# A change to a kernel

A Trainium2 kernel in raw Bass. Each change is traced through the code before it is run; then its result is given, and at the end why.

## The inputs

From the reference program:

~~~python
D_MODEL = 1024
BATCH = 1
SEQ = 256
DEPTH = 1
DEC_BATCH = 1
DEC_SEQ = 1024
PAST_LEN = 512
GRID_W = 64
HEAD_DIM = 64
ATTN_SCALE = HEAD_DIM ** -0.5
EPS = 1e-6
NA_HEADS = 8
NA_WIDTH = NA_HEADS * HEAD_DIM
NA_KH = 8
NA_KW = 16
NA_QCB = 16
NA_KCB = 32
NA_NCB = GRID_W // NA_QCB
WA_Q_HEADS = 8
WA_KV_HEADS = 2
WA_GROUP = WA_Q_HEADS // WA_KV_HEADS
WA_WIDTH = WA_Q_HEADS * HEAD_DIM
WA_KV_WIDTH = WA_KV_HEADS * HEAD_DIM
WINDOW = 128
WA_BLOCK = 128
ROPE_HALF = HEAD_DIM // 2
ROPE_BASE = 10000.0
IN_SPLITS = (NA_WIDTH, NA_WIDTH, NA_WIDTH, NA_WIDTH,
             WA_WIDTH, WA_KV_WIDTH, WA_KV_WIDTH, WA_WIDTH,
             D_MODEL, D_MODEL)
D_IN = 4 * NA_WIDTH + 2 * WA_WIDTH + 2 * WA_KV_WIDTH + 2 * D_MODEL
kernel_name = "hybrid_natten_swa_diffusion_step"
_drawn_inputs = setup_inputs
def setup_inputs(seed: int = 0) -> dict:
    key = jax.random.key(seed)
    ks = jax.random.split(key, 20)
    f32 = jnp.float32
    nrm = lambda k, shp, s: jax.random.normal(k, shp, f32) * s
    return {
        "x_prompt": nrm(ks[0], (BATCH, SEQ, D_MODEL), 1.0),
        "x_sample": nrm(ks[1], (DEC_BATCH, DEC_SEQ, D_MODEL), 1.0),
        "cache_a_k": nrm(ks[2], (DEC_BATCH, DEPTH, PAST_LEN, NA_HEADS, HEAD_DIM), 1.0),
        "cache_a_v": nrm(ks[3], (DEC_BATCH, DEPTH, PAST_LEN, NA_HEADS, HEAD_DIM), 1.0),
        "cache_b_k": nrm(ks[4], (DEC_BATCH, DEPTH, PAST_LEN, WA_KV_HEADS, HEAD_DIM), 1.0),
        "cache_b_v": nrm(ks[5], (DEC_BATCH, DEPTH, PAST_LEN, WA_KV_HEADS, HEAD_DIM), 1.0),
        "c": nrm(ks[6], (DEC_BATCH, D_MODEL), 1.0),
        "c_ctx": nrm(ks[7], (D_MODEL,), 1.0),
        "w_ada": nrm(ks[8], (DEPTH, D_MODEL, 3 * D_MODEL), D_MODEL ** -0.5),
        "b_ada": nrm(ks[9], (DEPTH, 3 * D_MODEL), 0.02),
        "w_in": nrm(ks[10], (DEPTH, D_MODEL, D_IN), D_MODEL ** -0.5),
        "rpb_a": nrm(ks[11], (DEPTH, NA_HEADS, 2 * NA_KH - 1, 2 * NA_KW - 1), 0.1),
        "sink_b": nrm(ks[12], (DEPTH, WA_Q_HEADS), 0.5),
        "w_br_a": nrm(ks[13], (DEPTH, NA_WIDTH, D_MODEL), NA_WIDTH ** -0.5),
        "w_br_b": nrm(ks[14], (DEPTH, WA_WIDTH, D_MODEL), WA_WIDTH ** -0.5),
        "w_out": nrm(ks[15], (DEPTH, D_MODEL, D_MODEL), D_MODEL ** -0.5),
        "final_norm_g": 1.0 + nrm(ks[16], (D_MODEL,), 0.02),
    }
def setup_inputs(seed=0):
    import zlib
    import numpy as np
    out = dict(_drawn_inputs(seed))
    spreads = {}
    factors = {'cache_a_k': 3.364,
     'cache_a_v': 3.015,
     'cache_b_k': 3.808,
     'cache_b_v': 3.406,
     'rpb_a': 64.0,
     'sink_b': 28.856,
     'final_norm_g': 8.197}
    for name, (base, spread) in spreads.items():
        noise = np.random.default_rng([zlib.crc32(name.encode()), seed]).standard_normal(out[name].shape)
        drawn = base * np.exp(spread * noise) if base else spread * noise
        out[name] = __import__('jax').numpy.asarray(drawn.astype(out[name].dtype))
    for name, factor in factors.items():
        out[name] = (out[name] * factor).astype(out[name].dtype)
    return out
~~~

## The kernel

This version passes the check below. Parts that the changes do not touch are left out, as marked.

~~~python
from contextlib import ExitStack
import numpy as np
import concourse.bass as bass
from concourse import mybir
F32 = mybir.dt.float32
F32R = mybir.dt.float32r
ALU = mybir.AluOpType
ACT = mybir.ActivationFunctionType
AX = mybir.AxisListType
P = 128
D = 1024
KD = D // P
LAT, PROMPT = 1024, 256
TOK = LAT + PROMPT
# ... lines 15 to 17 left out
ROWS = LAT // GRID_W
NA_HEADS, NA_KH, NA_KW = 8, 8, 16
CB = 8
CW = GRID_W // CB
# ... lines 22 to 28 left out
EPS = 1e-6
QSCALE = -(HD ** -0.5)
# ... lines 31 to 38 left out
NU = len(UNITS)
ENDS = [3, 6, 10]
# ... lines 41 to 45 left out
def split_mm(eng, out, lhs, rhs, n_k):
    for k in range(n_k):
        for i, (a, b) in enumerate(((0, 0), (0, 1), (1, 0))):
            mm = eng.matmul(out, lhs(a, k), rhs(b, k), start=(k == 0 and i == 0), stop=(k == n_k - 1 and i == 2))
    return mm
def front(nc, io, block, left, right, right_later, ident, scol, hm, wv, wkb, wt, wraw, craw, w_in, w_hi, w_lo):
    def sem(name):
        return nc.alloc_semaphore(name=name)
    ccol, bcol, modf, ss, rms, rstd, epsc = left["ccol"], left["bcol"], left["modf"], left["ss"], left["rms"], left["rstd"], left["epsc"]
# ... lines 55 to 68 left out
    HW = VH * HD // 2
# ... lines 70 to 78 left out
    ENDS = [7, 6]
# ... lines 80 to 83 left out
        sem(n) for n in ("silu_done", "scl_done", "mod_hi", "mod_lo", "ada_used", "mod_mm", "mod_row", "mod_col", "mod_ready"))
    sq_done, rms_done, rstd_done, xn_done, xt_done = (
        sem(n) for n in ("sq_done", "rms_done", "rstd_done", "xn_done", "xt_done"))
    h_done, hi_done, lo_done, wv_hi, wv_lo, wk_hi, wk_lo = (
        sem(n) for n in ("h_done", "hi_done", "lo_done", "wv_hi", "wv_lo", "wk_hi", "wk_lo"))
    k_mm, k_raw, k_swp, k_cos, k_sin, k_rot, k_hi, k_lo, k_copy = (
        sem(n) for n in ("k_mm", "k_raw", "k_swp", "k_cos", "k_sin", "k_rot", "k_hi", "k_lo", "k_copy"))
    mm_done, v_hi, v_lo, v_copy, out_done = (sem(n) for n in ("v_mm", "v_hi", "v_lo", "v_copy", "out_done"))
    v_out = [sem(f"v_out{i}") for i in range(4)]
    wg_in = [sem(f"wg_in{i}") for i in range(2)]
    g_acc, g_mm, g_row = (sem(n) for n in ("g_acc", "g_mm", "g_row"))
# ... lines 95 to 120 left out
    def _(sp):
# ... lines 122 to 125 left out
        def load_ada(half, k):
# ... lines 127 to 129 left out
            sp.dma_start(ring(n), io["w_ada"][k * P:(k + 1) * P, half * D:(half + 1) * D]).then_inc(ring_in[n % RING], 16)
# ... lines 131 to 139 left out
        def load_gate(kg):
            if kg >= 2:
                sp.wait_ge(g_acc, 2 * (kg - 1))
            sp.dma_start(wgate(kg)[:, :], io["w_ada"][kg * P:(kg + 1) * P, 2 * D:3 * D]).then_inc(wg_in[kg % 2], 16)
# ... lines 144 to 174 left out
        sp.wait_ge(sq_done, XG[0][1])
# ... lines 176 to 214 left out
    def _(pool):
        pool.memset(scol[:, :, 2:4], 0.0).then_inc(const_set, 1)
        pool.memset(epsc[:, :], EPS).then_inc(const_set, 1)
# ... lines 218 to 222 left out
    def _(pe):
        def modulation(half, k):
            n = (SHIFT, SCALE)[half] + k
            end = k == ENDS[half]
            if (half, k) in SPLIT:
                j = SPLIT.index((half, k))
                pe.wait_ge(mod_lo, j + 1)
                for c in range(2):
                    for part in range(2):
                        mm = pe.matmul(v_ps[0:4, 2 * half + c, :], scl[:, k, :], mod_part(j, part)[:, c * 512:(c + 1) * 512],
                                       start=False, stop=(end and part == 1))
                    if end:
                        mm.then_inc(mod_mm, 1)
            else:
                ring_wait(pe, n)
                for c in range(2):
                    mm = pe.matmul(v_ps[0:4, 2 * half + c, :], scol[:, k, :], ring(n)[:, c * 512:(c + 1) * 512],
                                   start=(k == 0), stop=False)
            if not end:
                mm.then_inc(ada_used, 1)
        def columns(half):
            if half == 1:
                pe.wait_ge(mod_ready, 2)
            for b in range(KD):
# ... lines 247 to 249 left out
                mm = pe.transpose(mod_ps[:, 4 * blk:4 * blk + 4], modrow[:, b // 4, (b % 4) * P:(b % 4 + 1) * P],
                                  ident[0:4, 0:4])
            mm.then_inc(mod_col, 1)
        def transposed(i):
# ... lines 254 to 257 left out
            for t in range(XG[g][1]):
                mm = pe.transpose(t_ps[:, i % 2, t * P:(t + 1) * P], x(g)[:, t, k * P:(k + 1) * P], ident[:, :])
            mm.then_inc(xt_done, 1)
        def keys_chunk(g, k):
            t0, n = tokens(g)
            pe.wait_ge(lo_done, g * KD + k + 1)
            for i, (a, b) in enumerate(((0, 0), (0, 1), (1, 0))):
                mm = pe.matmul(k_ps[:, 0:n], wkb[:, a, k * P:(k + 1) * P], hm[:, b, k, t0:t0 + n],
                               start=(k == 0 and i == 0), stop=(k == KD - 1 and i == 2))
            if k == KD - 1:
                mm.then_inc(k_mm, 1)
        def value_unit(u):
            t, n = UNITS_V[u]
            pe.wait_ge(lo_done, KD * (1 if t < 4 else 2 if t < 8 else 3))
            if u == 0:
                for m, (k0, nk) in enumerate(VK):
                    pe.wait_ge(wv_lo, m + 1)
                    for k in range(k0, k0 + nk):
                        for i, (a, b) in enumerate(((0, 0), (0, 1), (1, 0))):
                            mm = pe.matmul(v_ps[:, 0, 0:HW], hm[:, a, k, 0:P], wv[:, b, k, 0:HW],
                                           start=(k == 0 and i == 0), stop=(k == KD - 1 and i == 2))
                mm.then_inc(mm_done, 1)
# ... lines 280 to 286 left out
        def gate_sum():
# ... lines 288 to 290 left out
            for c in range(2):
                for s in range(2):
                    mm = pe.matmul(t_ps[0:2, c, :], pick[:, 2 * s:2 * s + 2], gacc[:, s, c * 512:(c + 1) * 512],
                                   start=(s == 0), stop=(s == 1))
            mm.then_inc(g_mm, 1)
# ... lines 296 to 337 left out
    def _(act):
        def square(g, t):
# ... lines 340 to 342 left out
            if n > 0 and g > 0:
                act.wait_ge(sq_done, n)
            act.activation(x1[:, t, :] if g == 0 else junk[:, :], x(g)[:, t, :], ACT.Square, accum_out=ss[:, n:n + 1]).then_inc(sq_done, 1)
        def root(g):
            t0, n = XG[g]
            act.wait_ge(sq_done, t0 + n)
            act.activation(rms[:, t0:t0 + n], ss[:, t0:t0 + n], ACT.Sqrt, bias=epsc[:, 0:1], scale=1.0 / D
                           ).then_inc(rms_done, 1)
        def values_high(m):
            ring_wait(act, VALUES + m)
            act.activation(values_split(m, 0), values_raw(m), ACT.Copy).then_inc(wv_hi, 1)
        def modulate(i):
# ... lines 355 to 359 left out
            act.activation(h32[:, i % 2, 0:n], t_ps[:, i % 2, 0:n], ACT.Identity,
                           bias=modf[:, k, stream:stream + 1], scale=modf[:, KD + k, stream:stream + 1]
                           ).then_inc(h_done, 1)
        def keys(g):
# ... lines 364 to 371 left out
            act.activation((rot if g == 2 else raw)[:, 0:n], k_ps[:, 0:n], ACT.Copy).then_inc(k_raw, 1)
        def value(u):
# ... lines 374 to 377 left out
            if t >= 8:
                act.activation(vout[:, t - 8, n * HW:(n + 1) * HW], v_ps[:, u % 4, 0:HW], ACT.Copy).then_inc(v_copy, 1)
# ... lines 380 to 388 left out
        def mod_high(j):
            half, k = SPLIT[j]
            ring_wait(act, (SHIFT, SCALE)[half] + k)
            act.activation(mod_part(j, 0), ring((SHIFT, SCALE)[half] + k), ACT.Copy).then_inc(mod_hi, 1)
# ... lines 393 to 404 left out
        act.activation(wkb[:, 0, :], ring(KEYS), ACT.Copy).then_inc(wk_hi, 1)
# ... lines 406 to 408 left out
        act.activation(modrow[:, 0, :], v_ps[0:4, 2, :], ACT.Copy).then_inc(mod_row, 1)
# ... lines 410 to 441 left out
    def _(dve):
        def normalise(g):
            t0, n = XG[g]
            dve.wait_ge(rms_done, g + 1)
            dve.reciprocal(rstd[:, t0:t0 + n], rms[:, t0:t0 + n]).then_inc(rstd_done, 1)
# ... lines 447 to 469 left out
        def keys(g):
            t0, n = tokens(g)
            dve.wait_ge(k_raw, g + 1)
            if g < 2:
                dve.wait_ge(table_in, 32)
                dve.tensor_tensor(rot[:, :], raw[:, :], cos[:, t0:t0 + n], ALU.mult).then_inc(k_cos, 1)
                dve.stream_shuffle(swp[:, :], raw[:, :], SWAP16).then_inc(k_swp, 1)
                dve.wait_ge(k_swp, g + 1)
                dve.tensor_tensor(swp[:, :], swp[:, :], sin[:, t0:t0 + n], ALU.mult).then_inc(k_sin, 1)
                dve.wait_ge(k_sin, g + 1)
                dve.wait_ge(k_cos, g + 1)
                dve.tensor_tensor(rot[:, :], rot[:, :], swp[:, :], ALU.add).then_inc(k_rot, 1)
# ... lines 482 to 501 left out
        def gate_product(kg):
            dve.wait_ge(wg_in[kg % 2], 16 * (kg // 2 + 1))
            for s in range(2):
# ... lines 505 to 508 left out
                else:
                    dve.wait_ge(g_acc, 2 * (kg - 1) + s + 1)
                    dve.scalar_tensor_tensor(out=gacc[:, s, :], in0=wgate(kg)[:, :], scalar=scol[:, kg, s:s + 1],
                                             in1=gacc[:, s, :], op0=ALU.mult, op1=ALU.add).then_inc(g_acc, 1)
        mods = mod_ps[:, 0:8 * KD].rearrange("p (b s) -> p b s", s=4)
        bias = bcol[:, :].rearrange("p (b o) -> p b o", o=1)
# ... lines 515 to 524 left out
        for t in range(2, XG[0][1]):
            dve.tensor_tensor_reduce(x1[:, t, :], x0[:, t, :], x0[:, t, :], 1.0, 0.0, ALU.mult, ALU.add, ss[:, t:t + 1]
                                     ).then_inc(sq_done, 1)
# ... lines 528 to 538 left out
        dve.tensor_tensor(modf[:, 0:KD, :], modf[:, 0:KD, :], mods[:, 0:KD, 2:4], ALU.add).then_inc(mod_ready, 1)
# ... lines 540 to 548 left out
        dve.tensor_tensor(modf[:, KD:, :], modf[:, KD:, :], mods[:, KD:, 2:4], ALU.add).then_inc(mod_ready, 1)
# ... lines 550 to 577 left out
        for c in range(2):
            dve.tensor_tensor(grow[:, c * 512:(c + 1) * 512], t_ps[0:2, c, :], brow[c], ALU.add).then_inc(g_row, 1)
# ... lines 580 to 582 left out
def pairs(nc, io, block, hm, ident, wt, wraw, craw, w_in, w_hi, w_lo, tiles, own, counts, earlier_stage, branch, f=None):
    A = branch == "a"
    def sem(name):
        return nc.alloc_semaphore(name=f"{name}_{branch}")
# ... lines 587 to 609 left out
    NG = PROJ * 3
# ... lines 611 to 625 left out
    proj_done, xa, xd, x_used = sem("proj_done"), sem("xa"), sem("xd"), sem("x_used")
    vw_in, m1_done, o_out = sem("vw_in"), sem("m1_done"), sem("o_out")
    if A:
        comb_in = [sem("comb_in0"), sem("comb_in1")]
        ko_done, ko_out, q2_zero = (sem(n) for n in ("ko_done", "ko_out", "q2_zero"))
        stored, v_lo = earlier_stage
    else:
        const_in, band_in, kk_in, m3_done, esk_done, den_done = (
            sem(n) for n in ("const_in", "band_in", "kk_in", "m3_done", "esk_done", "den_done"))
        r_raw, r_swp, r_cos, r_sin, r_rot, nsk_done = (
            sem(n) for n in ("r_raw", "r_swp", "r_cos", "r_sin", "r_rot", "nsk_done"))
# ... lines 637 to 662 left out
        both = s_ps[:, 2 * t:2 * t + 2, :].rearrange("p a b -> p (a b)")
# ... lines 664 to 693 left out
    def _(sp):
# ... lines 695 to 700 left out
        def body(p, last):
# ... lines 702 to 720 left out
            def load_bias(h):
                sp.wait_ge(m_done, pb * 2 * STEPS)
                sp.dma_start(comb[:, h, :], io["bias"][2 * p + h]).then_inc(comb_in[h], 16)
# ... lines 724 to 773 left out
    def _(pe):
        def body(p, last):
            pb = p + base
            pe.wait_ge(exp_done, pb * 2 * STEPS)
            def project(n):
# ... lines 779 to 785 left out
                mm = split_mm(pe, s_ps[:, bank, 0:tn], lambda a, k: tile(i, a, k),
                              lambda b, k: hm[:, b, k, t0:t0 + tn], KD)
                mm.then_inc(proj_done, 1)
            def unit(u):
# ... lines 790 to 796 left out
                mm = split_mm(pe, d_ps[:, 0:n], lambda a, k: tile(i, a, k), lambda b, k: hm[:, b, k, t0:t0 + n], KD)
                mm.then_inc(d_done, 1)
            def score(s, t, out, rhs, head=None):
# ... lines 800 to 805 left out
                cols = lambda ap: ap[..., q0:q0 + P]
                pe.matmul(out, cols(q1[:, h, :]), rhs(h, slice(0, P)), start=True, stop=False)
                return pe.matmul(out, cols(q2[:, h, :]), rhs(h, slice(0, P)), start=False, stop=True)
            def scores(s):
# ... lines 810 to 824 left out
                for t in range(2):
                    if s == 0:
                        for head in range(2):
                            mm = score(s, t, prompt_scores(t, head), lambda h, r: kk[r, h, LAT:TOK], head)
# ... lines 829 to 831 left out
                    mm = score(s, t, near_bank(s, t), lambda h, r: kk[r, h, near])
                mm.then_inc(s_done, 1)
            def transposes(s, c):
# ... lines 835 to 839 left out
                for b, (kb, t) in enumerate(chunk_blocks(s)[c]):
                    mm = pe.transpose(t_ps[:, n % 2, b * P:(b + 1) * P], probs_block(s, t, kb), ident[:, :])
                mm.then_inc(t_done, 1)
            def weighted(s, half):
# ... lines 844 to 864 left out
                for n, (v, b0, c0, nb) in enumerate(work):
                    for part in range(2):
                        mm = pe.matmul(o_ps[:, c0 * P:(c0 + nb) * P], v, pt[:, part, b0 * P:(b0 + nb) * P],
# ... lines 868 to 871 left out
                mm.then_inc(pvb_done if half else pva_done, 1)
# ... lines 873 to 897 left out
    def _(act):
# ... lines 899 to 903 left out
        def body(p, last):
            pb = p + base
            def split_keys():
                act.wait_ge(craw_in, (loads(p) + 1) * 32)
                for h in range(2):
                    r0 = HD * h
                    act.activation(kc[r0:r0 + HD, h, :], craw[r0:r0 + HD, 0:PAST], ACT.Copy,
                                   scale=QSCALE if A else 1.0).then_inc(ckh, 1)
            def split_values():
                act.activation(vc[:, :, :, 0:HD],
                               craw[:, PAST:PAST + 4 * CH * HD].rearrange("p (b h c) -> p b h c", h=CH, c=HD),
                               ACT.Copy).then_inc(cvh, 1)
            def projected(n):
# ... lines 917 to 920 left out
                if A and n < 3:
                    sign = -1.0 if g == 2 else 1.0
                    act.activation(by_column(q1[0:HD, 0, :], g), rows(bank[0:HD, :], g), ACT.Copy, scale=sign).then_inc(xa, 1)
                    act.wait_ge(xd, p * 9 + 2 * n + 1)
                    act.activation(by_column(q1[0:HD, 1, :], g), rows(bank[HD:P, :], g), ACT.Copy, scale=sign).then_inc(xa, 1)
                elif A:
                    act.activation(by_column(kk[0:HD, 0, :], g), rows(bank[0:HD, :], g), ACT.Copy).then_inc(xa, 1)
                else:
# ... lines 929 to 932 left out
                    act.activation((rot if g == 2 else raw)[:, 0:tn], bank, ACT.Copy, scale=QSCALE).then_inc(r_raw, 1)
# ... lines 934 to 942 left out
            def high(s, chunks):
                for c in chunks:
                    n = chunk0[s] + c
                    cols = len(chunk_blocks(s)[c]) * P
# ... lines 947 to 953 left out
            def exps(s):
                for t in range(2):
                    n = pb * 2 * STEPS + 2 * s + t + 1
                    act.wait_ge(m_done, n)
                    if t == 0:
                        act.wait_ge(t_done, chunk_base(p) + (chunk0[s - 1] + min(2, chunks[s - 1]) if s > 0 else 0))
                        act.wait_ge(r_done, pb * STEPS + s)
                    if s == 0:
                        for h in range(2):
                            c = 2 * t + h
                            ex = act.activation(prompt_probs(t, h), prompt_scores(t, h), ACT.Exp, bias=mx[:, c:c + 1],
                                                scale=-1.0, accum_out=den[:, c:c + 1])
                            if h == 1:
                                ex.then_inc(exp_done, 1)
                            if not A:
                                es = act.activation(esk[:, c:c + 1], nsk[:, h:h + 1], ACT.Exp, bias=mx[:, c:c + 1],
                                                    scale=-1.0)
# ... lines 971 to 973 left out
                    act.activation(probs_run(s, t), scores_run(s, t), ACT.Exp, bias=mx[:, t:t + 1], scale=-1.0,
                                   accum_out=den[:, t:t + 1]).then_inc(exp_done, 1)
# ... lines 976 to 982 left out
            def gate(u):
# ... lines 984 to 988 left out
                act.activation(gst[:, u % 2, 0:n], d_ps[:, 0:n], ACT.Copy).then_inc(g_done, 1)
            def tile_high(n):
                i = SPLITS[n][0] if not (last and n == 3) else 2
                act.wait_ge(w_in, (p * TILES + BEFORE + n + 1) * 16)
                if A:
                    sem, value = [(proj_done, p * NG + 3), (proj_done, p * NG + 6), (d_done, pb * NU + ENDS[0]),
                                  (d_done, pb * NU + ENDS[1]), (d_done, pb * NU + ENDS[2])][n]
                else:
                    sem, value = [(d_done, pb * NU), (proj_done, p * NG + 3), (d_done, pb * NU + ENDS[0]),
                                  (d_done, pb * NU + ENDS[1 if last else 2])][n]
                act.wait_ge(sem, value)
# ... lines 1000 to 1005 left out
            def low_half(s):
# ... lines 1007 to 1011 left out
                cols = 4 * P if s == 0 else 2 * P
                if A and s == 0:
                    act.wait_ge(ko_out, (p + 1) * 16)
                act.activation(otmp[0:HD, 0:cols], o_ps[HD:P, 0:cols], ACT.Copy).then_inc(ot_done, 1)
# ... lines 1016 to 1070 left out
    def _(dve):
# ... lines 1072 to 1074 left out
        else:
            dve.wait_ge(sink_in, 16)
            dve.tensor_scalar(nsink[:, :], sink[:, :], -1.0, None, ALU.mult).then_inc(nsk_done, 1)
            dve.wait_ge(nsk_done, 1)
        def body(p, last):
# ... lines 1080 to 1082 left out
            def split_keys():
                for h in range(2):
                    r0, r1 = HD * h, HD * (1 - h)
                    dve.wait_ge(ckh, loads(p) * 2 + h + 1)
                    dve.scalar_tensor_tensor(out=kc[r1:r1 + HD, h, :], in0=craw[r0:r0 + HD, 0:PAST],
                                             scalar=QSCALE if A else 1.0, in1=kc[r0:r0 + HD, h, :].bitcast(F32),
                                             op0=ALU.mult, op1=ALU.subtract).then_inc(c_split, 1)
# ... lines 1090 to 1094 left out
            def projected(n):
# ... lines 1096 to 1100 left out
                if A and n < 3 and g == 2:
                    dve.tensor_scalar(q1[HD:P, 1, tok], bank[HD:P, :], -1.0, None, ALU.mult).then_inc(xd, 1)
                    dve.wait_ge(xa, p * 9 + 2 * n + 1)
                    dve.tensor_scalar(q1[HD:P, 0, tok], bank[0:HD, :], -1.0, None, ALU.mult).then_inc(xd, 1)
# ... lines 1105 to 1123 left out
                elif A:
# ... lines 1125 to 1127 left out
                    if g == 2:
                        dve.wait_ge(ko_out, p * 16)
                        dve.tensor_scalar(kout[:, :], bank, 1.0 / KEY_SCALE, None, ALU.mult).then_inc(ko_done, 1)
# ... lines 1131 to 1135 left out
                else:
                    dve.wait_ge(r_raw, p * 3 + n + 1)
                    if g < 2:
                        dve.wait_ge(const_in, 32)
                        dve.wait_ge(x_used, p * NG + n)
                        dve.tensor_tensor(rot[:, :], raw[:, :], cos[:, tok], ALU.mult).then_inc(r_cos, 1)
                        dve.stream_shuffle(swp[:, :], raw[:, :], SWAP16).then_inc(r_swp, 1)
                        dve.wait_ge(r_swp, p * 2 + g + 1)
                        dve.tensor_tensor(swp[:, :], swp[:, :], sin[:, tok], ALU.mult).then_inc(r_sin, 1)
                        dve.wait_ge(r_sin, p * 2 + g + 1)
                        dve.wait_ge(r_cos, p * 2 + g + 1)
                        dve.tensor_tensor(rot[:, :], rot[:, :], swp[:, :], ALU.add).then_inc(r_rot, 1)
# ... lines 1148 to 1156 left out
            def low(s, chunks):
                for c in chunks:
                    n = chunk0[s] + c
                    cols = len(chunk_blocks(s)[c]) * P
                    dve.wait_ge(hi_done, chunk_base(p) + n + 1)
                    dve.tensor_tensor(pt[:, 1, c * 512:c * 512 + cols], t_ps[:, n % 2, 0:cols],
                                      pt[:, 0, c * 512:c * 512 + cols].bitcast(F32), ALU.subtract).then_inc(lo_done, 1)
# ... lines 1164 to 1203 left out
            def normalise(s):
# ... lines 1205 to 1208 left out
                if A:
                    dve.reciprocal(rden[:, 0:n], den[:, 0:n]).then_inc(r_done, 1)
                else:
                    dve.wait_ge(esk_done, p * 2 * STEPS + 2 * s + 2)
                    dve.tensor_tensor(den2[:, 0:n], den[:, 0:n], esk[:, 0:n], ALU.add).then_inc(den_done, 1)
                    dve.wait_ge(den_done, p * STEPS + s + 1)
                    dve.reciprocal(rden[:, 0:n], den2[:, 0:n]).then_inc(r_done, 1)
                dve.wait_ge(r_done, pb * STEPS + s + 1)
# ... lines 1217 to 1240 left out
            def add_halves(s):
# ... lines 1242 to 1251 left out
                elif A:
                    h, j = (s - 1) // 4, (s - 1) % 4
                    dst = grid(ost[HD * h:HD * h + HD, :], 0, ROWS, 2 * CW * j, 2 * CW).rearrange("p r (t c) -> p t r c", t=2)
                    dve.tensor_tensor(dst, o_ps[0:HD, 0:2 * P].rearrange("p (t r c) -> p t r c", t=2, c=CW),
                                      otmp[0:HD, 0:2 * P].rearrange("p (t r c) -> p t r c", t=2, c=CW), ALU.add
                                      ).then_inc(o_done, 1)
                else:
                    for t in range(2):
                        last = dve.tensor_tensor(ost[HD * t:HD * t + HD, (s - 1) * P:s * P],
                                                 o_ps[0:HD, t * P:(t + 1) * P], otmp[0:HD, t * P:(t + 1) * P], ALU.add)
# ... lines 1262 to 1300 left out
CT = 256
PIECES = 4
GSLOTS = 4
CHUNKS_ = TOK // CT
WT = 2 * KD
def weight(f, m, part):
    return f["wb"][m][:, part, :] if m < KD else f["wo"][m - KD][:, part, :]
# ... lines 1308 to 1312 left out
def tile_high_f(act, f, m):
    act.wait_ge(f["w_in"][(m - 2) % 4], ((m - 2) // 4 + 1) * 16)
    act.activation(weight(f, m, 0), weight_raw(f, m), ACT.Copy).then_inc(f["w_hi"], 1)
# ... lines 1316 to 1319 left out
def load_first(sp, f, io, n):
    for which, d in enumerate(("gates_d", "o_d")):
        sp.dma_start(f["oz0"][:, n, which, :, :], io[d][2 * n:2 * n + 2, :, 0:CT].rearrange("b p t -> p b t")
# ... lines 1323 to 1326 left out
def first_gated(dve, f, n):
    oz0, og = f["oz0"], f["og"]
    dve.wait_ge(f["silu_done"], n + 1)
    dve.tensor_tensor(oz0[:, n, 1, :, :], oz0[:, n, 1, :, :], oz0[:, n, 0, :, :], ALU.mult).then_inc(f["og_prod"], 1)
# ... lines 1331 to 1335 left out
def finish_tables(nc, own):
    def sem(name):
        return nc.alloc_semaphore(name=f"{name}_f")
    f = dict(own)
    f["w_in"] = [sem(f"w_in{s}") for s in range(4)]
    f["first_in"] = [sem(f"first_in{n}") for n in range(PIECES)]
    for n in ("w_hi", "w_lo", "silu_done", "og_prod", "og_hi", "og_lo"):
        f[n] = sem(n)
    return f
def finish(nc, io, block, f, counts, w_lo, o_out_a, ko_out, o_out, x_used):
    def sem(name):
        return nc.alloc_semaphore(name=f"{name}_f")
    og, oz, oz0, gt, tp, mg, x, y, gate, gain = (
        f[n] for n in ("og", "oz", "oz0", "gt", "tp", "mg", "x", "y", "gate", "gain"))
    ss, rms, rstd, epsc = (f[n] for n in ("ss", "rms", "rstd", "epsc"))
    b_ps, y_ps, wb, wo = f["b_ps"], f["y_ps"], f["wb"], f["wo"]
# ... lines 1352 to 1355 left out
    g_out = [counts["g_out0"], counts["g_out1"]]
    oz_in = f["first_in"][0:2]
    gt_in = [sem(f"gt_in{s}") for s in range(GSLOTS)]
    sig_done, b_prod, summed, mg_hi, mg_lo = (sem(n) for n in ("sig", "b_prod", "summed", "mg_hi", "mg_lo"))
    b_done = [sem("b_done0"), sem("b_done1")]
    x_in, y_out = [sem("x_in0"), sem("x_in1")], [sem("y_out0"), sem("y_out1")]
    gate_in, gain_in, eps_set = sem("gate_in"), sem("gain_in"), sem("eps_set")
    y_mm, gated, res, sq_done, rms_done, r_done, y_done = (
        sem(n) for n in ("y_mm", "gated", "res", "sq", "rms", "r", "y"))
# ... lines 1365 to 1370 stand in the diff
            body(i, False, False)
        body(CHUNKS_ - 1, False, True)
    @block.sync
    def _(sp):
        def load_w(m):
            if m >= 6:
                wait_split(sp, f, m - 4)
            src = io["w_br"][m] if m < KD else io["w_out"][:, m - KD, :]
            sp.dma_start(weight_raw(f, m), src).then_inc(w_in[(m - 2) % 4], 16)
        def load_oz(i, n):
            tok = bass.ds(i * CT, CT)
# ... lines 1382 to 1384 left out
            for which in range(2):
                sp.dma_start(oz[:, n % 2, which, :, :], srcs[which]).then_inc(oz_in[n % 2], 16)
        def load_gt(i, j):
            src = io["gates_d"][8:24, :, bass.ds(i * CT, CT)].rearrange("(w j) p t -> j p w t", w=2)[j]
# ... lines 1389 to 1411 left out
        def body(i, first, last):
# ... lines 1413 to 1417 left out
            if first:
                load_w(WT - 1)
                sp.dma_start(gain[:, :], io["gain"].to_broadcast([P, D])).then_inc(gain_in, 16)
# ... lines 1421 to 1423 left out
            for e in range(2):
                src = io["x"][bass.ds(i * CT + e * P, P), :]
                if first:
                    wait_split(sp, f, WT - 2 + e)
                else:
                    sp.wait_ge(sq_done, i * 2 + e - 1)
                sp.dma_start(x[:, e, :], src).then_inc(x_in[e], 16)
            stream = io["gate_d"][bass.ds(i // (LAT // CT), 1), :].to_broadcast([P, D])
            if not first:
                sp.wait_ge(gated, i * 4)
            sp.dma_start(gate[:, :], stream).then_inc(gate_in, 16)
            if not last:
                load_oz(i + 1, 2)
                load_oz(i + 1, 3)
                for j in range(GSLOTS):
                    load_gt(i + 1, j)
# ... lines 1440 to 1450 stand in the diff
            act.wait_ge(oz_in[n % 2], ((i - 1) * (PIECES // 2) + n // 2 + 2) * 32)
            act.activation(oz[:, n % 2, 1, :, :], oz[:, n % 2, 1, :, :], ACT.Silu).then_inc(silu_done, 1)
        def sigmoid(i, j):
            g = gt[(j + 2) % GSLOTS]
            act.wait_ge(gt_in[j % GSLOTS], (i * (KD // GSLOTS) + j // GSLOTS + 1) * 16)
            act.activation(g[:, :, :], g[:, :, :], ACT.Sigmoid).then_inc(sig_done, 1)
        def root(i, e):
            act.wait_ge(res, i * 4 + 2 * e + 2)
            act.activation(x[:, e, :], y[:, e, :], ACT.Square, accum_out=ss[:, e:e + 1]).then_inc(sq_done, 1)
            act.wait_ge(sq_done, i * 2 + e + 1)
            act.activation(rms[:, e:e + 1], ss[:, e:e + 1], ACT.Sqrt, bias=epsc[:, 0:1], scale=1.0 / D
                           ).then_inc(rms_done, 1)
        act.wait_ge(eps_set, 1)
        def body(i, first, last):
            sigmoid(i, 0)
            sigmoid(i, 1)
            if not first:
                for e in range(2):
                    root(i - 1, e)
            for j in range(KD):
                if 0 < j < KD - 1:
                    sigmoid(i, j + 1)
                if first:
                    for m in EXTRA[j]:
                        tile_high_f(act, f, m)
                act.wait_ge(summed, i * KD + j + 1)
                act.activation(mg[:, 0, j, :], tp[:, j % 2, 0, :], ACT.Copy).then_inc(mg_hi, 1)
            if not last:
# ... lines 1479 to 1486 stand in the diff
        def og_low(i, n):
            pool.wait_ge(og_hi, i * PIECES + n + 1)
            pool.tensor_tensor(og[:, n, 1, :, :], oz[:, n % 2, 0, :, :], og[:, n, 0, :, :].bitcast(F32), ALU.subtract
                               ).then_inc(og_lo, 1)
        pool.memset(epsc[:, 0:1], EPS).then_inc(eps_set, 1)
        def body(i, first, last):
            for j in range(KD):
                pool.wait_ge(b_prod, (i * KD + j) * 2 + 2)
                pool.tensor_tensor(tp[:, j % 2, 0, :], tp[:, j % 2, 0, :], tp[:, j % 2, 1, :], ALU.add
                                   ).then_inc(summed, 1)
                pool.wait_ge(mg_hi, i * KD + j + 1)
                pool.tensor_tensor(mg[:, 1, j, :], tp[:, j % 2, 0, :], mg[:, 0, j, :].bitcast(F32), ALU.subtract
# ... lines 1499 to 1504 left out
    def _(pe):
        pe.wait_ge(exp_done, ALL * 2 * STEPS)
        def body(i, first, last):
            def branch(j, br):
# ... lines 1509 to 1516 left out
                split_mm(pe, b_ps[:, j % 2, br, 0:CT],
                         lambda a, k: wb[j][:, a, (4 * br + k) * P:(4 * br + k + 1) * P],
                         lambda b, k: og[:, 2 * br + k // 2, b, k % 2, :], 4).then_inc(b_done[br], 1)
            for j0 in range(0, KD, 2):
                if first and j0 == 0:
                    for br in range(2):
                        branch(0, br)
                        branch(1, br)
                    continue
                for j in range(j0, j0 + 2):
                    for br in range(2):
                        branch(j, br)
            if first:
# ... lines 1530 to 1539 stand in the diff
            for e in range(2):
                if first:
                    for k in range(KD):
                        pe.wait_ge(mg_lo, i * KD + k + 1)
                        wait_split(pe, f, KD + k)
                        for n in range(2):
                            output(e, n, k)
# ... lines 1547 to 1552 stand in the diff
                        output(e, n, k)
        turns(pe, body)
    @block.vector
    def _(dve):
        def gate_o(i, n):
            dve.wait_ge(silu_done, i * PIECES + n + 1)
            dve.tensor_tensor(oz[:, n % 2, 0, :, :], oz[:, n % 2, 0, :, :], oz[:, n % 2, 1, :, :], ALU.mult
                              ).then_inc(og_prod, 1)
            dve.wait_ge(og_prod, i * PIECES + n + 1)
            if n == 0:
                dve.wait_ge(b_done[1], i * KD)
            dve.tensor_copy(og[:, n, 0, :, :], oz[:, n % 2, 0, :, :]).then_inc(og_hi, 1)
        def scaled(i, e):
            dve.wait_ge(rms_done, i * 2 + e + 1)
            dve.reciprocal(rstd[:, e:e + 1], rms[:, e:e + 1]).then_inc(r_done, 1)
# ... lines 1568 to 1573 stand in the diff
                dve.wait_ge(sig_done, i * KD + j + 1)
                if not (first and j < 2):
                    dve.wait_ge(mg_lo, i * KD + j - 1)
                for br in range(2):
                    dve.wait_ge(b_done[br], i * KD + j + 1)
                    dve.tensor_tensor(tp[:, j % 2, br, :], b_ps[:, j % 2, br, 0:CT], gt[(j + 2) % GSLOTS][:, br, :], ALU.mult
                                      ).then_inc(b_prod, 1)
                if j == 1 and not first:
                    for e in range(2):
                        scaled(i - 1, e)
                if first:
                    for m in EXTRA[j]:
                        tile_low_f(dve, f, m)
            if not last:
                for n in range(PIECES):
                    gate_o(i + 1, n)
            if first:
                dve.wait_ge(gain_in, 16)
            dve.wait_ge(gate_in, (i + 1) * 16)
            for e in range(2):
# ... lines 1594 to 1599 stand in the diff
                    dve.tensor_tensor(y[:, e, half], y_ps[:, e, half], gate[:, half], ALU.mult).then_inc(gated, 1)
                    dve.wait_ge(gated, i * 4 + 2 * e + n + 1)
                    dve.tensor_tensor(y[:, e, half], y[:, e, half], x[:, e, half], ALU.add).then_inc(res, 1)
                if last:
                    scaled(i, e)
        turns(dve, body)
COUNTS = ("craw_in", "c_split", "ckh", "cvh", "s_done", "m_done", "exp_done", "r_done", "p_done", "t_done",
          "hi_done", "lo_done", "pva_done", "pvb_done", "ot_done", "o_done", "d_done", "g_done")
TILES_TOTAL = 3 + 5 * PAIRS + 4 * PAIRS
GAP0, GAP1, GAP2 = 896, 512, 344
def build(nc, io):
    w_in, w_hi, w_lo = (nc.alloc_semaphore(name=n) for n in ("w_in", "w_hi", "w_lo"))
# ... lines 1612 to 1615 left out
    with ExitStack() as ctx:
        hm = sb(ctx, "h", [P, 2, KD, TOK], F32R)
        ident = sb(ctx, "ident_sb", [P, P])
        with ExitStack() as first:
            small = {n: sb(first, n, shape, side="right") for n, shape in (
                ("ccol", [P, KD, 2]), ("scol", [P, KD, 4]), ("bcol", [P, 2 * KD]), ("modf", [P, 2 * KD, 2]),
                ("ss", [P, 12]), ("rms", [P, 12]), ("rstd", [P, 12]), ("epsc", [P, 1]), ("pick", [P, 4]))}
            small["scl"] = sb(first, "scl", [P, KD, 4], F32R, "right")
            small["junk"] = sb(first, "junk", [P, D], mybir.dt.bfloat16, "right")
            wv = sb(first, "wv", [P, 2, KD, VH * HD], F32R, "right")
            wkb = sb(first, "wkb", [P, 2, D], F32R, "right")
            with ExitStack() as begin:
                left = dict(small, x1=sb(begin, "x1", [P, 4, D]), x2=sb(begin, "x2", [P, 2, D]),
                            h32=sb(begin, "h32", [P, 2, 512]))
                right = dict(wada=sb(begin, "wada", [P, 6, D], side="right"), x0=sb(begin, "x0", [P, 4, D], side="right"))
            wt = sb(ctx, "wt", [P, 3, 2, D], F32R)
            wraw = sb(ctx, "wraw", [P, D])
            craw = sb(ctx, "craw", [P, D])
            later = {n: sb(first, n, shape, dt, "right") for n, shape, dt in (
                ("cos", [P, LAT], F32), ("sin", [P, LAT], F32), ("raw", [P, 512], F32), ("swp", [P, 512], F32),
                ("rot", [P, 512], F32), ("kst", [P, 2, TOK], F32R), ("vst", [P, 4, VH // 2, 2 * HD], F32R),
                ("vout", [P, 2, VH * HD], F32), ("kout", [P, PROMPT], F32), ("gw", [P, D], F32))}
# ... lines 1638 to 1660 left out
    with ExitStack() as ctx:
        wb = [wt[:, 0, :, :], wt[:, 1, :, :]] + [sb(ctx, f"wb{j}", [P, 2, D], F32R) for j in range(2, KD)]
        wo = [sb(ctx, f"wo{k}", [P, 2, D], F32R) for k in range(4)]
        sb(ctx, "kept", [P, P + 4 * D])
        wo.append(sb(ctx, "wo4", [P, 2, D], F32R))
        own_f = {"y": sb(ctx, "y_f", [P, 2, D])}
        wo += [sb(ctx, f"wo{k}", [P, 2, D], F32R) for k in range(5, KD)]
        own_f.update({n: sb(ctx, n + "_f", shape) for n, shape in (
            ("x", [P, 2, D]), ("gate", [P, D]), ("gain", [P, D]), ("kept", [P, GAP2]))})
        own_f["mg"] = sb(ctx, "mg", [P, 2, KD, CT], F32R)
        own_f["tp"] = sb(ctx, "tp", [P, 2, 2, CT])
        own_f["oz"] = sb(ctx, "oz", [P, 2, 2, 2, CT])
        own_f["gt"] = [sb(ctx, f"gt{n}", [P, 2, CT]) for n in range(GSLOTS)]
        with ExitStack() as early:
            own_f["oz0"] = sb(early, "oz0", [P, PIECES, 2, 2, CT])
        own_f["og"] = sb(ctx, "og", [P, PIECES, 2, 2, CT], F32R)
        own_f["b_ps"] = ps(ctx, "b_ps", [P, 2, 2, 512])
        own_f["y_ps"] = ps(ctx, "y_ps", [P, 2, D])
        x = own_f["x"]
        own_f.update(wb=wb, wo=wo, stage=[x[:, 0, :], x[:, 1, :], wraw[:, :], craw[:, :]])
        own_f.update({n: tiles["norm_f"][:, 2 * i:2 * i + 2] for i, n in enumerate(("ss", "rms", "rstd", "epsc"))})
# ... lines 1682 to 1717 left out
def layout(x_prompt, x_sample, cache_a_k, cache_a_v, cache_b_k, cache_b_v, c, c_ctx, w_ada, b_ada, w_in, rpb_a,
# ... lines 1719 to 1730 left out
    cols = f(w_in)[0].reshape(KD, P, -1).transpose(1, 0, 2)
# ... lines 1732 to 1755 left out
    io = {}
# ... lines 1757 to 1759 left out
        io[name] = nc.dram_tensor(name, shape, F32, kind="Internal").ap()
    for name, shape in OUTS.items():
        io[name] = nc.dram_tensor(name, shape, F32, kind="ExternalOutput").ap()
# ... lines 1763 to 1769 left out
~~~

## The check

Each version is built for the chip and then run in the instruction-level simulator with its race detector on. The run must end, and the outputs must be finite and agree with the reference within bounds. A version can fail by a data race, a semaphore race, a deadlock, NaN or inf, wrong values, a read of memory that it has not written, or a refusal by the build. The simulator fills memory that was never written with NaN and refuses most reads of bytes that still belong to an earlier tile.

## Change 1, to the kernel above

~~~diff
--- before.py
+++ after.py
@@ -1365,6 +1365,12 @@
     ALL = 2 * PAIRS
     HALF = NU // 2
     EXTRA = [[4], [5, 6], [7], [8, 9], [10], [11, 12], [13], [14, 15]]
+    TAIL = [slice(0, 512), slice(512, 768), slice(768, 1024)]
+    tail_ss = [ss[:, 0:1], ss[:, 1:2], epsc[:, 1:2]]
+    tail_ps = [y_ps[:, 1, 0:512], y_ps[:, 1, 512:768], y_ps[:, 0, 0:256]]
+    tail_sum = rms[:, 0:1]
+    tail_junk = oz[:, 0, 0, :, :].rearrange("p a b -> p (a b)")
+    t_sum, t_gain, t_out = sem("t_sum"), sem("t_gain"), sem("t_out")
     def turns(eng, body):
         body(0, True, False)
         with eng.Fori(1, CHUNKS_ - 1) as i:
@@ -1440,11 +1446,14 @@
             for e in range(2):
                 dst = io["y"][bass.ds(i * CT + e * P, P), :]
                 sp.wait_ge(y_done, i * 2 + e + 1)
-                sp.dma_start(dst, y[:, e, :]).then_inc(y_out[e], 16)
+                if last and e == 1:
+                    sp.dma_start(dst[:, 0:512], y[:, e, 0:512]).then_inc(y_out[e], 16)
+                else:
+                    sp.dma_start(dst, y[:, e, :]).then_inc(y_out[e], 16)
         turns(sp, body)
         sp.wait_ge(ko_out, PAIRS * 16)
         sp.wait_ge(y_out[0], CHUNKS_ * 16)
-        sp.wait_ge(y_out[1], CHUNKS_ * 16)
+        sp.wait_ge(y_out[1], (CHUNKS_ + 1) * 16)
     @block.scalar
     def _(act):
         def silu(i, n):
@@ -1479,8 +1488,21 @@
                 for n in range(PIECES):
                     silu(i + 1, n)
             if last:
-                for e in range(2):
-                    root(i, e)
+                root(i, 0)
+                for q, cols in enumerate(TAIL):
+                    act.wait_ge(res, i * 4 + 2 + q + 1)
+                    if q > 0:
+                        act.wait_ge(sq_done, i * 2 + q + 1)
+                    act.activation(tail_junk[:, 0:cols.stop - cols.start], y[:, 1, cols], ACT.Square, accum_out=tail_ss[q]
+                                   ).then_inc(sq_done, 1)
+                act.wait_ge(t_sum, 3)
+                act.wait_ge(sq_done, i * 2 + 4)
+                act.activation(rms[:, 1:2], tail_ss[2], ACT.Sqrt, bias=tail_sum, scale=1.0 / D).then_inc(rms_done, 1)
+                act.wait_ge(t_gain, 3)
+                act.wait_ge(r_done, i * 2 + 2)
+                act.activation(y[:, 1, 512:], x[:, 1, 512:], ACT.Copy, scale=rstd[:, 1:2]).then_inc(t_out, 1)
+                act.wait_ge(t_out, 1)
+                act.dma_start(io["y"][i * CT + P:i * CT + 2 * P, 512:], y[:, 1, 512:]).then_inc(y_out[1], 16)
         turns(act, body)
     @block.gpsimd
     def _(pool):
@@ -1530,10 +1552,10 @@
                 pe.wait_ge(lo_done, CHUNKS_ALL)
                 pe.wait_ge(o_done, ALL * STEPS)
                 pe.wait_ge(g_done, ALL * NU)
-            def output(e, n, k):
+            def output(e, n, k, cols=None, out=None):
+                cols = cols or slice(n * 512, (n + 1) * 512)
                 for q, (a, b) in enumerate(((0, 0), (0, 1), (1, 0))):
-                    mm = pe.matmul(y_ps[:, e, n * 512:(n + 1) * 512], mg[:, a, k, e * P:(e + 1) * P],
-                                   wo[k][:, b, n * 512:(n + 1) * 512],
+                    mm = pe.matmul(out or y_ps[:, e, cols], mg[:, a, k, e * P:(e + 1) * P], wo[k][:, b, cols],
                                    start=(k == 0 and q == 0), stop=(k == KD - 1 and q == 2))
                 if k == KD - 1:
                     mm.then_inc(y_mm, 1)
@@ -1547,6 +1569,12 @@
                     continue
                 for n in range(2):
                     pe.wait_ge(gated, i * 4 + 2 * e + n - 3)
+                    if last and e == 1 and n == 1:
+                        pe.wait_ge(gated, i * 4 + 1)
+                        for q in (1, 2):
+                            for k in range(KD):
+                                output(e, n, k, TAIL[q], tail_ps[q])
+                        continue
                     for k in range(KD):
                         if e == 0 and n == 0:
                             pe.wait_ge(mg_lo, i * KD + k + 1)
@@ -1568,6 +1596,26 @@
             dve.wait_ge(r_done, i * 2 + e + 1)
             dve.scalar_tensor_tensor(out=y[:, e, :], in0=y[:, e, :], scalar=rstd[:, e:e + 1], in1=gain[:, :],
                                      op0=ALU.mult, op1=ALU.mult).then_inc(y_done, 1)
+        def tail(i):
+            for q, cols in enumerate(TAIL):
+                dve.wait_ge(y_mm, i * 4 + 2 + q + 1)
+                dve.tensor_tensor(y[:, 1, cols], tail_ps[q], gate[:, cols], ALU.mult).then_inc(gated, 1)
+                dve.wait_ge(gated, i * 4 + 2 + q + 1)
+                dve.tensor_tensor(y[:, 1, cols], y[:, 1, cols], x[:, 1, cols], ALU.add).then_inc(res, 1)
+                dve.wait_ge(res, i * 4 + 2 + q + 1)
+                dve.tensor_tensor(x[:, 1, cols], y[:, 1, cols], gain[:, cols], ALU.mult).then_inc(t_gain, 1)
+                if q == 1:
+                    dve.wait_ge(sq_done, i * 2 + 3)
+                    dve.tensor_tensor(tail_sum, tail_ss[0], tail_ss[1], ALU.add).then_inc(t_sum, 1)
+                    dve.wait_ge(t_sum, 1)
+                    dve.tensor_scalar(tail_sum, tail_sum, 1.0 / D, None, ALU.mult).then_inc(t_sum, 1)
+                    dve.wait_ge(t_sum, 2)
+                    dve.tensor_scalar(tail_sum, tail_sum, EPS, None, ALU.add).then_inc(t_sum, 1)
+            dve.wait_ge(rms_done, i * 2 + 2)
+            dve.reciprocal(rstd[:, 1:2], rms[:, 1:2]).then_inc(r_done, 1)
+            dve.wait_ge(r_done, i * 2 + 2)
+            dve.wait_ge(t_gain, 3)
+            dve.tensor_scalar(y[:, 1, 0:512], x[:, 1, 0:512], rstd[:, 1:2], None, ALU.mult).then_inc(y_done, 1)
         tile_low_f(dve, f, 3)
         def body(i, first, last):
             for j in range(KD):
@@ -1594,6 +1642,9 @@
                 dve.wait_ge(x_in[e], (i + 1) * 16)
                 if not first:
                     dve.wait_ge(y_out[e], i * 16)
+                if last and e == 1:
+                    tail(i)
+                    continue
                 for n in range(2):
                     half = slice(n * 512, (n + 1) * 512)
                     dve.wait_ge(y_mm, i * 4 + 2 * e + n + 1)
~~~

### Trace

1. The diff, hunk by hunk.
 - Setup: `TAIL` (512, 256, 256 columns), `tail_ss`, `tail_ps`, `tail_sum` = `rms[:, 0:1]`, `tail_junk` over `oz[:, 0, 0]`, semaphores `t_sum`, `t_gain`, `t_out`.
 - SP: in the last chunk with e=1 it stores columns 0:512 only; the final wait on `y_out[1]` becomes (CHUNKS_+1)*16.
 - ACT: `root(i, 0)`, three Squares, one Sqrt, a Copy into `y[:, 1, 512:]`, and a DMA from ACT.
 - PE: `output` takes `cols` and `out`; the last half is split into two 256-column groups.
 - DVE: new `tail(i)`, called for e=1 in the last body.

2. Counts on entry. CHUNKS_ = 1280/256 = 5, so the last body has i=4 as a Python int. On entry `y_mm`, `gated` and `res` stand at 16. `sq_done`, `rms_done`, `r_done` and `y_done` reach 8 once `root(3, e)` and `scaled(3, e)` have run inside body 4. Chunk 4 with e=0 then gives `y_mm`, `gated`, `res` 17 and 18, and `sq_done`, `rms_done`, `r_done`, `y_done` 9.

3. PE increments. With e=1, n=0 the default `cols` gives 0:512 and `y_mm` 19. With n=1, q=1 gives 20 and q=2 gives 21, each at k=7 on the third product. DVE waits `i * 4 + 2 + q + 1` = 19, 20, 21. The shapes agree: `wo[k][:, b, 512:768]` is 256 columns and `tail_ps[1]` is 256; the third pair is 768:1024 with `y_ps[:, 0, 0:256]`. A slice object is truthy, so `cols or` keeps it; an AP with elements should be too.

4. Does q=2 overwrite a bank still being read? `y_ps` is four 2 KiB banks per partition, and q=2 lands in the e=0, n=0 bank. Its reader is the DVE multiply that raises `gated` to 17, and `pe.wait_ge(gated, i * 4 + 1)` waits for 17. The q=1 group lands in the e=1, n=1 bank, last read at `gated` 16, and `i * 4 + 2 * e + n - 3` = 16. While DVE reads the q=0 bank, PE writes other banks. Each group opens with `start` at k=0, q=0 in a bank with no other open group, so the zero region harms nothing. The two groups reuse `q` only as separate local loop names.

5. `ss` and `epsc` columns. `norm_f` is sliced 0:2, 2:4, 4:6, 6:8, so `epsc[:, 1:2]` is column 7, away from the bias in column 6. Its declared width is in left-out lines. Can Square q=0 overwrite `ss[:, 0]` before the Sqrt of `root(4, 0)` has read it? ACT waits `res` 19, which DVE issues in `tail`, after `scaled(4, 0)` waited `rms_done` 9. The Sqrt is therefore complete. `ss[:, 1]` was last read by the Sqrt of `root(3, 1)`, waited the same way. Column 7 is written by its accumulator output before the last Sqrt reads it, behind `sq_done` 12.

6. Square chain. The increments are 10, 11, 12. Before q=1 ACT waits 10 and before q=2 it waits 11, which orders the repeated writes to `tail_junk`. DVE at q=1 waits `i * 2 + 3` = 11, meaning `ss[:, 0]` and `ss[:, 1]` are in. SP's waits on `sq_done` for the x load reach 8 at most and precede these.

7. Is `oz[:, 0, 0]` idle when ACT writes junk? Its last readers are the Pool subtractions `og_low(4, n)` and the DVE copies. DVE's copy raises `og_hi`, which Pool awaits. Pool queues `og_low(4, 2)` before body 4's additions, and ACT has waited `summed` up to 40. The Trainium skill's GPSIMD page warns that consecutive Pool instructions do not synchronise the cores; yet the instruction that raises `summed` completes only when all eight cores are done, and each core works its own shares in sequence. So each core's earlier read is over by the time `summed` reaches 40. `load_oz(i + 1, ...)` for pieces 2 and 3 is skipped in the last body, so no DMA enters. The size is 2*256 = 512 columns, enough for q=0.

8. `tail_sum` in `rms[:, 0]`. ACT wrote it in `root(4, 0)` and DVE's reciprocal read it in `scaled(4, 0)`, which then waits `r_done` 9. The DVE add follows. The three steps wait `t_sum` 1 and 2 between them, which matters because the Trainium skill says the Vector engine's drain does not make a same-engine read-after-write safe. ACT waits `t_sum` 3 before using it as bias. Value: ss2/1024 + (ss0+ss1)/1024 + EPS, the same sum as the former root. The write to `rms[:, 1]` follows the reciprocal of `scaled(3, 1)`, waited by `r_done` 8 on DVE.

9. y and x hazards. DVE: multiply, wait `gated` 19/20/21, add, wait `res` 19/20/21, then gain product into `x[:, 1, cols]`, whose only other reader, the add, is done. ACT's Squares read y while DVE reads y, which is harmless. ACT's Copy into `y[:, 1, 512:]` needs the gain products (`t_gain` 3) and its own Squares (`sq_done` 12); both are waited. DVE's final write to `y[:, 1, 0:512]` needs Square q=0, covered by the wait at 11, and its own product, covered by `t_gain` 3. `rstd[:, 1:2]` is read behind `r_done` 10 on both engines. The previous reader of `rstd[:, 1]` fed `y_done` 8 and then the store counted by `y_out[1]` 64, which DVE waited.

10. Deadlock? DVE at q=1 stops for `sq_done` 11, which needs `res` 20, already issued before that wait. ACT's Square q=2 needs `res` 21, which DVE issues after the sums. The Sqrt needs `t_sum` 3, issued earlier. DVE's reciprocal needs `rms_done` 10 from that Sqrt, and ACT's Copy needs `r_done` 10 from the reciprocal. The chain runs forward.

11. Stores. `y_out[1]` takes 5*16 from SP and 16 from ACT, 96 in all, and SP waits 96. Could the ACT store help satisfy DVE's `y_out[1] >= 64`? That store follows `r_done` 10, raised by DVE after the wait, as does SP's fifth store, so only the first four count. The last wait needs every increment, so mixed partial counts from two queues cannot meet it early. ACT waits `t_out` 1 before its DMA; SP waits `y_done` 10. Rows 1152:1280 are split at column 512, and the two stores are disjoint.

12. Operands. The Copy takes a `[P, 1]` fp32 scale, which the Trainium skill lists for ACTIVATE as a per-partition pointer; the printed Identity uses the form. Whether the builder treats Copy differently is not printed. The `tensor_scalar` forms match printed ones, and the left-out semaphore total grows by three only.

13. Weighing. No certain fault was found. The riskiest new access is the q=2 matmul into the bank of e=0, closed by `pe.wait_ge(gated, i * 4 + 1)`; next is the shared `y_out[1]`, closed by the full total of 96. The forecast is a pass, with residual doubt over the Copy's pointer scale and the unseen width of `norm_f`.

Verdict before the run: it passes the check (chance of passing: 83 in 100).

### Result

The version passed the check. It also gave the right result on a Trainium2 chip.

## Why change 1 passed

A near version failed with a data race:

~~~text
PsumBankConflict: PSUM bank conflict (core 0): DVE READ(y_ps) and the earlier PE WRITE(y_ps) both use PSUM bank 7, partitions 0-31, and nothing orders them: the earlier instruction is PE instruction #7407 and engine DVE is only synchronized with PE instructions through #7388.
Prior Instruction I-13940 :  PE Matmult out=[dt.float32@y_ps_set+1792:[[2048, 128], [1, 256]]] in=[dt.float32r@wo6_set+768:[[2048, 128], [1, 256]], dt.float32r@mg_set+1664:[[4096, 128], [1, 128]]] start_tensor_calc=False stop_tensor_calc=False tile_size=(128, 128) tile_position=(0, 0) 
[cut]
~~~

From that version to this one:

~~~diff
--- before.py
+++ after.py
@@ -1368,4 +1368,5 @@
     TAIL = [slice(0, 512), slice(512, 768), slice(768, 1024)]
     tail_ss = [ss[:, 0:1], ss[:, 1:2], epsc[:, 1:2]]
+    tail_ps = [y_ps[:, 1, 0:512], y_ps[:, 1, 512:768], y_ps[:, 0, 0:256]]
     tail_sum = rms[:, 0:1]
     tail_junk = oz[:, 0, 0, :, :].rearrange("p a b -> p (a b)")
@@ -1552,8 +1553,8 @@
                 pe.wait_ge(o_done, ALL * STEPS)
                 pe.wait_ge(g_done, ALL * NU)
-            def output(e, n, k, cols=None):
+            def output(e, n, k, cols=None, out=None):
                 cols = cols or slice(n * 512, (n + 1) * 512)
                 for q, (a, b) in enumerate(((0, 0), (0, 1), (1, 0))):
-                    mm = pe.matmul(y_ps[:, e, cols], mg[:, a, k, e * P:(e + 1) * P], wo[k][:, b, cols],
+                    mm = pe.matmul(out or y_ps[:, e, cols], mg[:, a, k, e * P:(e + 1) * P], wo[k][:, b, cols],
                                    start=(k == 0 and q == 0), stop=(k == KD - 1 and q == 2))
                 if k == KD - 1:
@@ -1570,7 +1571,8 @@
                     pe.wait_ge(gated, i * 4 + 2 * e + n - 3)
                     if last and e == 1 and n == 1:
-                        for cols in TAIL[1:]:
+                        pe.wait_ge(gated, i * 4 + 1)
+                        for q in (1, 2):
                             for k in range(KD):
-                                output(e, n, k, cols)
+                                output(e, n, k, TAIL[q], tail_ps[q])
                         continue
                     for k in range(KD):
@@ -1598,5 +1600,5 @@
             for q, cols in enumerate(TAIL):
                 dve.wait_ge(y_mm, i * 4 + 2 + q + 1)
-                dve.tensor_tensor(y[:, 1, cols], y_ps[:, 1, cols], gate[:, cols], ALU.mult).then_inc(gated, 1)
+                dve.tensor_tensor(y[:, 1, cols], tail_ps[q], gate[:, cols], ALU.mult).then_inc(gated, 1)
                 dve.wait_ge(gated, i * 4 + 2 + q + 1)
                 dve.tensor_tensor(y[:, 1, cols], y[:, 1, cols], x[:, 1, cols], ALU.add).then_inc(res, 1)
~~~

The easiest place to break is the split of the last half-row into two 256-column matmul groups. `y_ps` holds four 2 KiB banks, so columns 512:768 and 768:1024 of `y_ps[:, 1]` share one bank. PE finishes the first group, raises `y_mm` to 20 and starts the second while DVE reads the first.

The near version did this. Its message names a PE write at `y_ps_set+1792`, which is 1024 + 768, in bank 7, with DVE synchronized only through PE #7388. Operands `wo6_set+768` and `mg_set+1664` (6·256 + 128) mean k=6, first product: instruction 19 of the second group, and 7388 + 19 = 7407. The DVE read is not named by address; it is likely the q=1 multiply of 512:768.

The passing version puts the third piece in `y_ps[:, 0, 0:256]`, another bank, and DVE reads it through `tail_ps[q]`. That bank held chunk 4's first e=0 half, so `pe.wait_ge(gated, i * 4 + 1)` waits for 17, when DVE has read it.

The deciding rule, from the message and the Trainium skill's PSUM page: two engines must be ordered per bank and quadrant, even at disjoint columns. That page makes the near version's collision an error on trn2; not run there.

The trace in hindsight. The forecast was right. One clause is false: step 12 says "The `tensor_scalar` forms match printed ones", but every `tensor_scalar` printed in the kernel takes a plain number, while the tail's last one takes the pointer `rstd[:, 1:2]`; the pass shows that this form is accepted. Step 4 decided it: it puts q=1 in the e=1, n=1 bank and q=2 in the e=0, n=0 bank, and closes the reuse with `gated` 17. It says only "While DVE reads the q=0 bank, PE writes other banks"; the q=1 read against the q=2 write, where the near version failed, follows from its placement but is never stated. Step 13 names the reuse of the e=0 bank, not this pair.

Step 7 rested on Pool's order in left-out lines, step 5 on the unseen width of `norm_f`, and step 3 guessed that an AP is truthy ("should be too"). The pass settles the last two and the Copy's pointer scale in step 12, for the builder.

To carry over. When a matmul output is split so that one piece is read while the next is computed, work out each piece's 2 KiB PSUM bank: disjoint columns in one bank and quadrant still conflict. If a piece moves to a used bank, check the wait on that bank's last reader.
